# A change to a kernel

A Trainium2 kernel in Tile for eight cores. Each change is traced through the code before it is run; then its result is given, and at the end why.

## The inputs

From the reference program:

~~~python
D_MODEL = 1024
BATCH = 1
SEQ = 1024
DEPTH = 1
DEC_BATCH = 1
DEC_SEQ = 1024
PAST_LEN = 128
D_MIX = D_MODEL
MLA_HEADS = 4
NOPE_DIM = 128
ROPE_DIM = 64
V_DIM = 128
QK_DIM = NOPE_DIM + ROPE_DIM
Q_LORA = 256
KV_LORA = 128
ROPE_THETA = 10000.0
Q_BLOCK = 128
MLA_WIDTH = MLA_HEADS * V_DIM
FOURIER_WIDTH = D_MIX - MLA_WIDTH
F_GROUPS = 8
F_GROUP_DIM = FOURIER_WIDTH // F_GROUPS
D_IN = Q_LORA + KV_LORA + ROPE_DIM + FOURIER_WIDTH
D_FF = int(math.ceil(8 * D_MODEL / 3 / 256) * 256)
N_MOD = 6
EPS = 1e-6
kernel_name = "hybrid_mla_fnet_adaln_encoder"
_drawn_inputs = setup_float32
def setup_float32(seed: int = 0) -> dict:
    key = jax.random.key(0)
    ks = jax.random.split(key, 24)
    f32 = jnp.float32
    def nrm(k, shape, fan_in, mult=1.0):
        return jax.random.normal(k, shape, f32) * (mult * fan_in ** -0.5)
    def gain(k, shape):
        return 1.0 + 0.05 * jax.random.normal(k, shape, f32)
    return {
        "x_prompt": jax.random.normal(ks[0], (BATCH, SEQ, D_MODEL), f32),
        "x_sample": jax.random.normal(ks[1], (DEC_BATCH, DEC_SEQ, D_MODEL), f32),
        "c_prompt": jax.random.normal(ks[2], (BATCH, D_MODEL), f32),
        "c_sample": jax.random.normal(ks[3], (DEC_BATCH, D_MODEL), f32),
        "w_ada": nrm(ks[4], (DEPTH, D_MODEL, N_MOD * D_MODEL), D_MODEL, 0.5),
        "b_ada": 0.02 * jax.random.normal(ks[5], (DEPTH, N_MOD * D_MODEL), f32),
        "g_mix": gain(ks[6], (DEPTH, D_MODEL)),
        "w_in": nrm(ks[7], (DEPTH, D_MODEL, D_IN), D_MODEL),
        "g_q_lat": gain(ks[8], (DEPTH, Q_LORA)),
        "w_uq": nrm(ks[9], (DEPTH, Q_LORA, MLA_HEADS * QK_DIM), Q_LORA),
        "g_kv_lat": gain(ks[10], (DEPTH, KV_LORA)),
        "w_ukv": nrm(ks[11], (DEPTH, KV_LORA, MLA_HEADS * (NOPE_DIM + V_DIM)), KV_LORA),
        "w_four": nrm(ks[12], (DEPTH, F_GROUPS, F_GROUP_DIM, F_GROUP_DIM), F_GROUP_DIM),
        "w_out": nrm(ks[13], (DEPTH, D_MIX, D_MODEL), D_MIX),
        "g_ffn": gain(ks[14], (DEPTH, D_MODEL)),
        "w_gate": nrm(ks[15], (DEPTH, D_MODEL, D_FF), D_MODEL),
        "w_up": nrm(ks[16], (DEPTH, D_MODEL, D_FF), D_MODEL),
        "w_down": nrm(ks[17], (DEPTH, D_FF, D_MODEL), D_FF),
        "g_final": gain(ks[18], (D_MODEL,)),
    }
def setup_float32(seed=0):
    import zlib
    import numpy as np
    out = dict(_drawn_inputs(seed))
    spreads = {}
    factors = {'b_ada': 2.799,
     'g_mix': 6.41,
     'g_q_lat': 8.0,
     'w_uq': 3.144,
     'g_kv_lat': 8.0,
     'g_ffn': 3.898}
    for name, (base, spread) in spreads.items():
        noise = np.random.default_rng([zlib.crc32(name.encode()), seed]).standard_normal(out[name].shape)
        drawn = base * np.exp(spread * noise) if base else spread * noise
        out[name] = __import__('jax').numpy.asarray(drawn.astype(out[name].dtype))
    for name, factor in factors.items():
        out[name] = (out[name] * factor).astype(out[name].dtype)
    return out
def setup_inputs():
    return {k: jnp.asarray(v).astype(jnp.bfloat16) for k, v in setup_float32(0).items()}
~~~

## The kernel

This version passes the check below. Parts that the changes do not touch are left out, as marked.

~~~python
import math
import ml_dtypes
import numpy as np
import concourse.bass as bass
import concourse.tile as tile
from concourse import mybir
from concourse.libnrt import PhysicalAddress, get_dma_mask_from_physical, logical_to_physical_core_id
BF = mybir.dt.bfloat16
F32 = mybir.dt.float32
H = mybir.dt.float16
I32 = mybir.dt.int32
AF = mybir.ActivationFunctionType
ALU = mybir.AluOpType
AX = mybir.AxisListType
EPS = 1e-6
GROUP = [list(range(8))]
ALL8 = ("core_a", "core_b", "hbm")
NF = 22
SC = 1.0 / math.sqrt(192.0)
def input_shard_spec():
    return {
        "x_prompt": (None, ALL8, None),
        "x_sample": (None, ALL8, None),
        "c_prompt": (None, ALL8),
        "c_sample": (None, ALL8),
        "w_ada": (None, ALL8, None),
        "w_four": (None, ("core_b", "hbm"), None, None),
    }
def _consts():
# ... lines 30 to 35 left out
    to = two_pi * np.outer(n, ko)
    tab = np.concatenate([np.cos(te), np.sin(te)[:, :256], np.cos(to), np.sin(to)], axis=1)
    tab = np.concatenate([tab, np.zeros((512, 1))], axis=1)
    tab = tab.reshape(4, 128, 1026).transpose(1, 0, 2)
# ... lines 40 to 60 left out
        tab=np.ascontiguousarray(tab).astype(np.float16),
# ... lines 62 to 64 left out
def kernel(tc, ins, outs):
    nc = tc.nc
    K = {k: nc.inline_tensor(v, name="cst_" + k) for k, v in _consts().items()}
    V, A, G, T = nc.vector, nc.scalar, nc.gpsimd, nc.tensor
    KB = 1024
    with tc.sbuf_pool(name="sb", bufs=1) as sb, \
            tc.sbuf_pool(name="wk", bufs=2) as wk, \
            tc.sbuf_pool(name="mm", bufs=1) as mm, \
            tc.tile_pool(name="dr", bufs=1, space=bass.MemoryType.DRAM) as dr, \
            tc.psum_pool(name="psa", bufs=2) as psa, \
            tc.psum_pool(name="psb", bufs=4) as psb:
        def big():
            return psa.tile([128, 1024], F32, name="big", tag="big")
        def small(shape=(128, 512), dt=F32):
            return psb.tile(list(shape), dt, name="small", tag="small")
        size_of = {BF: 2, H: 2, F32: 4}
        cur = [0]
        def at(off, name, shape, dt):
            n = size_of[dt]
            for d in shape[1:]:
                n *= d
            cur[0] = off + (n + 31) // 32 * 32
            return mm.tile(list(shape), dt, name=name, offset=off)
        def nxt(name, shape, dt):
            return at(cur[0], name, shape, dt)
        wada = at(32 * KB, "wada", [128, 6144], BF)
        hT = at(44 * KB, "hT", [128, 8, 2, 128], H)
        win = at(16 * KB, "win", [128, 8, 960], BF)
# ... lines 93 to 104 left out
        tab = at(64 * KB, "tab", [128, 4, 1026], H)
# ... lines 106 to 108 left out
        fs = nxt("fs", [128, 8, 128], H)
        fa = nxt("fa", [128, 8, 128], H)
        uv = nxt("uv", [128, 2, 4, 128], H)
        pq = nxt("pq", [128, 2, 514], H)
        ys = nxt("ys", [128, 8, 128], H)
# ... lines 114 to 116 left out
        abm = nxt("abm", [128, 3, 128], H)
        cs = nxt("cs", [128, 3, 128], H)
        assert cur[0] <= 92 * KB, cur[0]
        vta = at(92 * KB, "vta", [128, 8, 256], H)
        wk_s = at(100 * KB, "wk_s", [128, 4, 256], H)
        qab = nxt("qab", [128, 4, 2, 128], H)
        qpe = nxt("qpe", [128, 2, 2, 128], H)
        ya = nxt("ya", [128, 8, 128], H)
        qsw = nxt("qsw", [128, 2, 2, 128], H)
        assert cur[0] <= 108 * KB, cur[0]
        wout = at(108 * KB, "wout", [128, 8, 1024], BF)
# ... lines 128 to 131 left out
        PE_, SP_ = mybir.EngineType.PE, mybir.EngineType.SP
        order_cm = tc.manual_schedule(engines={PE_, SP_, mybir.EngineType.DVE, mybir.EngineType.Activation})
        order_cm.__enter__()
        def after(ins, dep):
            tc.add_manual_dep(ins.ins, dep.ins.name, mybir.DependencyInfo(mybir.DependencyClass.Sync, mybir.DependencyReason.DATA), reason="paced load")
            return ins
        pool_last = [None]
        def pool_chain(ins):
            if pool_last[0] is not None:
                tc.add_manual_dep(ins.ins, pool_last[0].ins.name, mybir.DependencyInfo(mybir.DependencyClass.NoSync, mybir.DependencyReason.DATA), reason="pool order")
            pool_last[0] = ins
            return ins
        def marker():
            t = wk.tile([1, 8], F32, name="mark", tag="mark", bufs=8)
            return pool_chain(G.memset(t[:], 0.0))
        def exchange(dst, src, pat, stream):
            with tc.collective(replica_groups=GROUP, shared_outs=[dst], sems=1, stream=stream) as cx:
                inc = cx.remote_dma_broadcast_einops(dst, src, remote_sem=cx.sems[0], **{pat[0]: pat[1]})
                cx.wait_inc(cx.sems[0], inc, acquire=[dst])
            pool_chain(cx.last_trigger)
            return marker()
        def rroot2(ss, n):
            ms = wk.tile([128, 1], F32, name="ms", tag="ms1", bufs=4)
            r = wk.tile([128, 1], F32, name="r", tag="r1", bufs=4)
            add = ss[:, 0:1]
            for j in range(1, ss.shape[1] - 1):
                t = wk.tile([128, 1], F32, name="msp", tag="msp", bufs=4)
                pool_chain(G.tensor_tensor(t[:], add, ss[:, j:j + 1], ALU.add))
                add = t[:]
            pool_chain(G.tensor_scalar(ms[:], ss[:, ss.shape[1] - 1:], add, n * EPS, ALU.add, ALU.add))
            pool_chain(G.tensor_tensor(r[:], ms[:], nhalf[:, 0:1], ALU.pow))
            return r
        def rroot(ss, n, width):
            r = wk.tile([128, width], F32, name="r", tag=f"r{width}", bufs=4)
            ms = wk.tile([128, width], F32, name="ms", tag=f"ms{width}", bufs=4)
            pool_chain(G.tensor_scalar(ms[:], ss, n * EPS, None, ALU.add))
            pool_chain(G.tensor_tensor(r[:], ms[:], nhalf[:, 0:width], ALU.pow))
            return r
        c2 = sb.tile([128, 2], BF, name="c2")
        nc.sync.dma_start(c2[:, 0:1], ins["c_prompt"][:].rearrange("o p -> p o"))
        nc.scalar.dma_start(c2[:, 1:2], ins["c_sample"][:].rearrange("o p -> p o"))
        ids = sb.tile([128, 256], H, name="ids")
        idb, idt = ids[:, 0:128].bitcast(BF), ids[:, 128:256]
        nhalf = sb.tile([128, 2], F32, name="nhalf")
        V.memset(nhalf[:], -0.5)
        V.memset(stg[:], 0.0)
        V.memset(pq[:, 1, 512:514], 0.0)
        V.memset(w4[:], 0.0)
        for lo in range(0, 2048, 1024):
            nc.sync.dma_start(wada[:, lo:lo + 1024], ins["w_ada"][0][:, lo:lo + 1024])
        nc.sync.dma_start(xs[:, 0, :], ins["x_prompt"][0])
        nc.sync.dma_start(ids[:], K["ident"][:])
# ... lines 184 to 188 left out
        for row, nm, nr in ((0, "g_mix", 8), (19, "b_ada", 48), (18, "g_kv_lat", 1), (8, "g_ffn", 8), (16, "g_q_lat", 2)):
# ... lines 190 to 193 left out
        warm = sb.tile([1, 8], F32, name="warm")
        V.memset(warm[:], 0.0)
        A.activation(warm[:], warm[:], AF.Tanh)
        wsrc = ins["w_in"][0].rearrange("(k p) f -> p k f", p=128)
        def load_win(lo, hi, step):
            return [nc.sync.dma_start(win[:, k:k + step, lo:hi], wsrc[:, k:k + step, lo:hi]) for k in range(0, 8, step)]
        th = sb.tile([128, 2], F32, name="th")
        A.activation(th[:], c2[:], AF.Tanh, scale=0.5)
        scv = sb.tile([128, 2], H, name="scv")
        V.scalar_tensor_tensor(scv[:], th[:], 1.0, c2[:], ALU.add, ALU.mult)
        def matvec_psum(cts):
            p = small((128, 2 * len(cts)))
            for i, ct in enumerate(cts):
                T.matmul(p[:, 2 * i:2 * i + 2], lhsT=wada[:, ct * 128:(ct + 1) * 128], rhs=scv[:], start=True, stop=True)
            return p
        def matvec_copy(p, nm):
            m = sb.tile([128, p.shape[1]], F32, name=nm)
            V.tensor_scalar(m[:], p[:], 0.5, None, ALU.mult)
            return m
        def gather_cols(m):
            allm = sb.tile([128, 8, m.shape[1]], F32, name="all" + m.name)
            trig = exchange(allm[:], m[:], ("repeat", "R p f -> S p R f"), m.name)
            return allm, trig
        def total(allm):
            s = sb.tile([128, allm.shape[2] // 2, 2], F32, name="sum" + allm.name)
            V.tensor_reduce(s[:].rearrange("p a b -> p (a b)"), allm[:].rearrange("p r f -> p f r"), AX.X, ALU.add)
            return s
        def dummy(n):
            p = small()
            for _ in range(n):
                T.matmul(p[:], lhsT=idt, rhs=wada[:, 0:512], start=True, stop=True)
        ssx = sb.tile([128, 2], F32, name="ssx")
        rx = []
        def x_scale(s):
            jnk = wk.tile([128, 1024], BF, name="jnk", tag="jnk", bufs=1)
            A.activation(jnk[:], xs[:, s, :], AF.Square, accum_out=ssx[:, s:s + 1])
            rx.append(rroot(ssx[:, s:s + 1], 1024.0, 1))
# ... lines 231 to 235 left out
        for lo in (3072, 4096, 2048, 5120):
# ... lines 237 to 251 left out
        def finish_mod(s, bcols, gcol, nm):
            sh = sb.tile([128, 16, 2], F32, name="mb" + nm)
            V.tensor_tensor(sh[:], s[:], bcols.unsqueeze(2).to_broadcast([128, 16, 2]), ALU.add)
            a = sb.tile([128, 8, 2], F32, name="a" + nm)
            V.scalar_tensor_tensor(a[:], sh[:, 8:16, :], 1.0, gcol.unsqueeze(2).to_broadcast([128, 8, 2]), ALU.add, ALU.mult)
            return a, sh
        def x_scaled(s):
            xn = wk.tile([128, 1024], H, name="xn", tag="xn")
            V.tensor_scalar(xn[:], xs[:, s, :], rx[s][:], 32.0, ALU.mult, ALU.mult)
            return xn
        def x_turn(xn):
            p = small((128, 8, 128), H)
            for k in range(8):
                T.transpose(p[:, k, :], xn[:, k * 128:(k + 1) * 128], idt)
            return p
# ... lines 267 to 269 left out
        colv = sb.tile([128, 128], F32, name="colv")
# ... lines 271 to 289 left out
        gqs = sb.tile([128, 2], F32, name="gqs")
        V.tensor_scalar(gqs[:], gq, 16.0 * SC, None, ALU.mult)
        zkv = small((128, 2, 192))
        for s in range(2):
            for k in range(8):
                T.matmul(zkv[:, s, :], lhsT=hT[:, k, s, :], rhs=win[:, k, 256:448], start=(k == 0), stop=(k == 7))
        ssk = sb.tile([128, 2], F32, name="ssk")
        for s in range(2):
            jnk = wk.tile([128, 1024], BF, name="jnk", tag="jnk", bufs=1)
            A.activation(jnk[:, 0:128], zkv[:, s, 0:128], AF.Square, accum_out=ssk[:, s:s + 1])
        rkv = rroot(ssk[:], 128.0, 2)
        def zf(s):
            p = small()
            for k in range(8):
                T.matmul(p[:], lhsT=hT[:, k, s, :], rhs=win[:, k, 448:960], start=(k == 0), stop=(k == 7))
            dst = fs[:, 4 * s:4 * s + 4, :].rearrange("p a b -> p (a b)")
            if s == 0:
                A.activation(dst, p[:], AF.Copy)
            else:
                V.tensor_copy(dst, p[:])
        zq = small((128, 2, 256))
        for s in range(2):
            for k in range(8):
                T.matmul(zq[:, s, :], lhsT=hT[:, k, s, :], rhs=win[:, k, 0:256], start=(k == 0), stop=(k == 7))
        V.tensor_tensor(kt1[:], zkv[:, :, 128:192], rk[:, 0:64].unsqueeze(1).to_broadcast([128, 2, 64]), ALU.mult)
        V.tensor_tensor(kt2[:, :, 0:32], zkv[:, :, 160:192], rk[:, 64:96].unsqueeze(1).to_broadcast([128, 2, 32]), ALU.mult)
        V.tensor_tensor(kt2[:, :, 32:64], zkv[:, :, 128:160], rk[:, 96:128].unsqueeze(1).to_broadcast([128, 2, 32]), ALU.mult)
        for d in range(2):
            V.tensor_tensor(kvn[:, 1, :, d * 64:d * 64 + 64], kt1[:], kt2[:], ALU.add)
        for s in range(2):
            V.tensor_scalar(kvn[:, 0, s, :], zkv[:, s, 0:128], rkv[:, s:s + 1], math.sqrt(128.0), ALU.mult, ALU.mult)
# ... lines 321 to 330 left out
        ssq = sb.tile([128, 2], F32, name="ssq")
        for s in range(2):
            jnk = wk.tile([128, 1024], BF, name="jnk", tag="jnk", bufs=1)
            A.activation(jnk[:, 0:256], zq[:, s, :], AF.Square, accum_out=ssq[:, s:s + 1])
        rq_ = rroot(ssq[:], 256.0, 2)
        kvT_p = small((128, 4, 128), H)
        for s in range(2):
            for j in range(2):
                T.transpose(kvT_p[:, 2 * s + j, :], kvn[:, j, s, :], idt)
        V.tensor_copy(kvs[:], kvT_p[:].rearrange("p a b -> p (a b)"))
        trigk = exchange(kva[:], kvs[:], ("repeat", "R p f -> S p R f"), "kva")
        kv4 = kva[:].rearrange("p r (a b) -> p r a b", a=4)
        zf(0)
        for hp in range(2):
            p2 = small((128, 2, 2, 128))
            for i in range(2):
                for k in range(2):
                    T.matmul(p2[:, k, i, :], lhsT=tr[hp][:, 2 * i + k, :], rhs=tr[hp][:, 4 + i, :], start=True, stop=True)
            A.activation(amat[:, :, 2 * hp:2 * hp + 2, :], p2[:], AF.Copy)
        for s in range(2):
            V.tensor_scalar(qn[:, s, :], zq[:, s, :], rq_[:, s:s + 1], None, ALU.mult)
        exchange(vta[:], kvn[:, 0].rearrange("p s f -> p (s f)"), ("repeat", "R p f -> S p R f"), "vta")
        qT_p = small((128, 2, 2, 128), H)
        for s in range(2):
            for k in range(2):
# ... lines 356 to 360 left out
        all2, _ = gather_cols(m2)
# ... lines 362 to 389 left out
        x2 = sb.tile([128, 2, 1024], F32, name="x2")
        h2T = sb.tile([128, 8, 2, 128], H, name="h2T")
        aT = sb.tile([128, NF, 2, 128], BF, name="aT")
        gab = sb.tile([128, 2, 2, 1024], H, name="gab")
        sps = {}
        prs, pts, rls, ons = {}, {}, {}, [None, None]
        def scores(u):
            s, h = divmod(u, 4)
            sp = big()
            bp = 64 * (h % 2)
            for half in range(2):
                T.matmul(sp[:, half * 512:(half + 1) * 512], lhsT=qab[:, h, s, :], rhs=kv4[:, 4 * half:4 * half + 4, 2 * s, :], start=True, stop=False)
            for half in range(2):
                lo = bp if u < 2 else 64 * half
                q = qpe if lo == bp else qsw
                T.matmul(sp[:, half * 512:(half + 1) * 512], lhsT=q[lo:lo + 64, h // 2, s, :], rhs=kv4[lo:lo + 64, 4 * half:4 * half + 4, 2 * s + 1, :], start=False, stop=True)
            sps[u] = sp
        def soft(u):
            sp = sps[u]
            nb = wk.tile([128, 1], F32, name="nb", tag="nb", bufs=4)
            V.tensor_reduce(nb[:], sp[:], AX.X, ALU.max, negate=True)
            pr = wk.tile([128, 1024], H, name="pr", tag="pr", bufs=2)
            ls = wk.tile([128, 1], F32, name="ls", tag="ls", bufs=8)
            A.activation(pr[:], sp[:], AF.Exp, bias=nb[:], accum_out=ls[:])
            prs[u] = pr
            rls[u] = ls
        def transposes(u):
            tp = small((128, 8, 128), H)
            for r in range(8):
                T.transpose(tp[:, r, :], prs[u][:, r * 128:(r + 1) * 128], idt)
            pt = wk.tile([128, 8, 128], H, name="pt", tag="pt", bufs=2)
            if u % 2 == 0:
                V.tensor_copy(pt[:], tp[:])
            else:
                A.activation(pt[:], tp[:], AF.Copy)
            pts[u] = pt
        def pv(u):
            s, h = divmod(u, 4)
            if h == 0:
                ons[s] = wk.tile([128, 4, 128], H, name="on", tag="on", bufs=2)
            o = small((128, 128))
            for r in range(8):
                T.matmul(o[:], lhsT=pts[u][:, r, :], rhs=vta[:, r, s * 128:(s + 1) * 128], start=(r == 0), stop=(r == 7))
            rl = wk.tile([128, 1], F32, name="rl", tag="rl", bufs=4)
            V.reciprocal(rl[:], rls[u][:])
            V.tensor_scalar(ons[s][:, h, :], o[:], rl[:], None, ALU.mult)
        yTs, oTs = [None, None], [None, None]
        def turn(s):
            p = small((128, 4, 128), H)
            for h in range(4):
                T.transpose(p[:, h, :], ons[s][:, h, :], idt)
            oTs[s] = wk.tile([128, 4, 128], H, name="oT", tag="oT", bufs=2)
            V.tensor_copy(oTs[s][:], p[:])
        def values(s):
            p = small((128, 4, 128))
            for h in range(4):
                T.matmul(p[:, h, :], lhsT=wk_s[:, h, 128:256], rhs=oTs[s][:, h, :], start=True, stop=True)
            yT = wk.tile([128, 4, 128], H, name="yT", tag="yT", bufs=2)
            A.activation(yT[:], p[:], AF.Copy)
            yTs[s] = yT
        ss2 = [sb.tile([128, 2], F32, name=f"ss2{s}") for s in range(2)]
        def project(s, half):
            o = small()
            c = slice(half * 512, (half + 1) * 512)
            for k in range(8):
                lh = ya[:, 4 * s + k, :] if k < 4 else yTs[s][:, k - 4, :]
                kk = k + 4 if k < 4 else k - 4
                T.matmul(o[:], lhsT=lh, rhs=wout[:, kk, c], start=(k == 0), stop=(k == 7))
            V.tensor_tensor(x2[:, s, c], o[:], gab[:, 0, s, c], ALU.mult)
            V.tensor_tensor(x2[:, s, c], x2[:, s, c], xs[:, s, c], ALU.add)
            jnk = wk.tile([128, 1024], BF, name="jnk", tag="jnk", bufs=1)
            A.activation(jnk[:, 0:512], x2[:, s, c], AF.Square, accum_out=ss2[s][:, half:half + 1])
        xns = [None, None]
        def norm2_x(s):
            r2 = rroot2(ss2[s][:], 1024.0)
            xns[s] = wk.tile([128, 1024], H, name="xn", tag="xn")
            V.tensor_scalar(xns[s][:], x2[:, s, :], r2[:], 32.0, ALU.mult, ALU.mult)
        def norm2(s):
            xn = xns[s]
            for half in range(2):
                p = small((128, 4, 128), H)
                for j in range(4):
                    k = 4 * half + j
                    T.transpose(p[:, j, :], xn[:, k * 128:(k + 1) * 128], idt)
                for j in range(4):
                    k = 4 * half + j
                    if half == 0:
                        A.activation(h2T[:, k, s, :], p[:, j, :], AF.Identity, scale=a2[:, k, s:s + 1], bias=b2[:, k, s:s + 1])
                    else:
                        V.tensor_scalar(h2T[:, k, s, :], p[:, j, :], a2[:, k, s:s + 1], b2[:, k, s:s + 1], ALU.mult, ALU.add)
        def fourier_a():
            for (src, lo, n, dst) in (
                (0, 0, 257, pq[:, 0, 0:514:2]),
                (0, 257, 256, pq[:, 1, 0:512:2]),
                (1, 513, 256, pq[:, 0, 1:512:2]),
                (1, 769, 256, pq[:, 1, 1:512:2]),
            ):
                p = small()
                for j in range(4):
                    T.matmul(p[:, 0:n], lhsT=uv[:, src, j, :], rhs=tab[:, j, lo:lo + n], start=(j == 0), stop=(j == 3))
                if src == 0:
                    A.activation(dst, p[:, 0:n], AF.Copy)
                else:
                    V.tensor_copy(dst, p[:, 0:n])
        def fourier_b():
            for half in range(2):
                p = small()
                if half == 0:
                    rp, rs_ = pq[:, 0, 0:512], pq[:, 1, 0:512]
                else:
                    rp, rs_ = pq[:, 0, 512:0:-1], pq[:, 1, 512:0:-1]
                T.matmul(p[:], lhsT=abm[:, 0, :], rhs=rp, start=True, stop=False)
                T.matmul(p[:], lhsT=abm[:, 2 if half == 0 else 1, :], rhs=rs_, start=False, stop=True)
                A.activation(ys[:, 4 * half:4 * half + 4, :].rearrange("p a b -> p (a b)"), p[:], AF.Copy)
            trigy = exchange(ya[:], ys[:], ("rearrange", "R p S f -> S p R f"), "ya")
        NCH = 11
        gsrc = ins["w_gate"][0].rearrange("(k p) f -> p k f", p=128)
        usrc = ins["w_up"][0].rearrange("(k p) f -> p k f", p=128)
        wd = [None] * NF
        def load_wd(lo, hi):
            for f in range(lo, hi):
                wd[f] = mm.tile([128, 1024], BF, name=f"wd{f}", offset=(88 + 2 * f) * KB)
                for h in range(2):
                    nc.sync.dma_start(wd[f][:, h * 512:(h + 1) * 512], ins["w_down"][0, f * 128:(f + 1) * 128, h * 512:(h + 1) * 512])
        sgs = {}
        def ffn_in(s, f0, wi):
            n = min(4, NF - f0)
            p = small()
            for i in range(n):
                for k in range(8):
                    T.matmul(p[:, i * 128:(i + 1) * 128], lhsT=gu[(f0 + i) // 2][:, wi, k, ((f0 + i) % 2) * 128:((f0 + i) % 2 + 1) * 128], rhs=h2T[:, k, s, :], start=(k == 0), stop=(k == 7))
            return p, n * 128
        def gate(s, f0):
            gp, w = ffn_in(s, f0, 0)
            t = wk.tile([128, 512], F32, name="tg", tag="tg")
            A.activation(t[:, 0:w], gp[:, 0:w], AF.Tanh, scale=0.5)
            sg = wk.tile([128, 512], H, name="sg", tag="sg")
            V.scalar_tensor_tensor(sg[:, 0:w], t[:, 0:w], 1.0, gp[:, 0:w], ALU.add, ALU.mult)
            sgs[s, f0] = sg
        def up(s, f0):
            p, w = ffn_in(s, f0, 1)
            V.tensor_tensor(aT[:, f0:f0 + w // 128, s, :], sgs[s, f0][:, 0:w].rearrange("p (a b) -> p a b", b=128), p[:, 0:w].rearrange("p (a b) -> p a b", b=128), ALU.mult)
        def gate_up(s, f0):
            gate(s, f0)
            up(s, f0)
        def finish2():
            mb = sb.tile([128, 32, 2], F32, name="mb2")
            mf = mb[:].rearrange("p a b -> p (a b)")
            h4 = sb.tile([128, 4, 64], F32, name="h4")
            pool_chain(G.tensor_tensor(h4[:], all2[:, 0:4, :], all2[:, 4:8, :], ALU.add))
            pool_chain(G.tensor_tensor(h4[:, 0:2], h4[:, 0:2, :], h4[:, 2:4, :], ALU.add))
            pool_chain(G.tensor_tensor(mf, h4[:, 0, :], h4[:, 1, :], ALU.add))
            pool_chain(G.tensor_tensor(mb[:], mb[:], bada[:, 16:48].unsqueeze(2).to_broadcast([128, 32, 2]), ALU.add))
            a = sb.tile([128, 8, 2], F32, name="a2")
            gac = sb.tile([128, 2, 2, 8], H, name="gac")
            pool_chain(G.tensor_copy(gac[:, 0], mb[:, 0:8, :].rearrange("p c s -> p s c")))
            pool_chain(G.tensor_scalar(gac[:, 1], mb[:, 24:32, :].rearrange("p c s -> p s c"), 0.5, None, ALU.mult))
            pool_chain(G.tensor_tensor(a[:], mb[:, 16:24, :], gffn.unsqueeze(2).to_broadcast([128, 8, 2]), ALU.mult))
            pool_chain(G.tensor_tensor(a[:], a[:], gffn.unsqueeze(2).to_broadcast([128, 8, 2]), ALU.add))
            return a, mb[:, 8:16, :], gac
        def gate_rows(gac):
            p = small((32, 128), H)
            T.transpose(p[:], gac[:].rearrange("p i s c -> p (i s c)"), idt)
            gr = sb.tile([32, 128], H, name="gr")
            V.tensor_copy(gr[:], p[:])
            gd = dr.tile([32, 128], H, name="gd")
            pool_chain(G.dma_start(gd[:], gr[:]))
            for i in range(2):
                row = gd[16 * i:16 * i + 16, :].rearrange("a b -> (a b)").rearrange("(o d) -> o d", o=1)
                pool_chain(G.dma_start(gab[:, i].rearrange("p s d -> p (s d)"), row.to_broadcast([128, 2048])))
        scores(0)
        scores(1)
        soft(0)
        soft(1)
        zf(1)
        exchange(fa[:], fs[:], ("rearrange", "R p S f -> S p R f"), "fa")
        transposes(0)
        scores(2)
        a2, b2, gac = finish2()
        soft(2)
        transposes(1)
        pv(0)
        scores(3)
        pv(1)
        soft(3)
        gate_rows(gac)
        V.tensor_tensor(uv[:, 0], fa[:, 0:4, :], fa[:, 4:8, :], ALU.add)
        V.tensor_tensor(uv[:, 1], fa[:, 0:4, :], fa[:, 4:8, :], ALU.subtract)
        transposes(2)
        scores(4)
        fourier_a()
        soft(4)
        transposes(3)
        pv(2)
        scores(5)
        soft(5)
        fourier_b()
        gu = [mm.tile([128, 2, 8, 256], BF, name=f"gu{j}", offset=8 * KB * j) for j in range(NCH)]
        for j in range(NCH):
            for i, sr in enumerate((gsrc, usrc)):
                for k in range(0, 8, 2):
                    nc.sync.dma_start(gu[j][:, i, k:k + 2, :], sr[:, k:k + 2, j * 256:(j + 1) * 256])
        pv(3)
        transposes(4)
        scores(6)
        turn(0)
        soft(6)
        pv(4)
        values(0)
        transposes(5)
        scores(7)
        pv(5)
        soft(7)
        project(0, 0)
        transposes(6)
        project(0, 1)
        pv(6)
        transposes(7)
        norm2_x(0)
        pv(7)
        turn(1)
        values(1)
        project(1, 0)
        norm2(0)
        project(1, 1)
        gate(0, 0)
        up(0, 0)
        norm2_x(1)
        gate(0, 4)
        norm2(1)
        up(0, 4)
        gate_up(0, 8)
        for f0 in range(12, NF, 4):
            gate_up(0, f0)
        load_wd(0, NF)
        gfin = sb.tile([128, 1024], BF, name="gfin")
        nc.sync.dma_start(gfin[:], ins["g_final"][:].rearrange("(o d) -> o d", o=1).to_broadcast([128, 1024]))
        for f0 in range(0, NF, 4):
            gate_up(1, f0)
        gf32 = sb.tile([128, 1024], BF, name="gf32")
        V.tensor_scalar(gf32[:], gfin[:], 32.0, None, ALU.mult)
        NOUT = 4
        def deliver(fo, yo, nm):
# ... lines 633 to 649 left out
        for s in range(2):
            fo = mm.tile([128, NOUT, 8, 1024 // NOUT], BF, name=f"fo{s}", offset=16 * KB * s)
            pool_chain(G.memset(fo[:].rearrange("p q r f -> p (q r f)"), 0.0))
            fos.append(fo)
        PIECES = ((0, 512), (512, 384), (896, 128))
        def down(s):
            ss = wk.tile([128, 3], F32, name="ss3", tag="ss3")
            xg = mm.tile([128, 1024], F32, name=f"xg{s}", offset=132 * KB)
            for i, (lo, w) in enumerate(PIECES):
# ... lines 659 to 662 left out
                t = wk.tile([128, 512], F32, name="tm", tag="tg")
                V.tensor_tensor(t[:, 0:w], o[:, 0:w], gab[:, 1, s, c], ALU.mult)
                V.tensor_tensor(x2[:, s, c], t[:, 0:w], x2[:, s, c], ALU.add)
                jnk = wk.tile([128, 1024], BF, name="jnk", tag="jnk", bufs=1)
# ... lines 667 to 669 left out
            yo = wk.tile([128, 1024], BF, name="yo", tag="xn")
# ... lines 671 to 681 left out
~~~

## The check

Each version is built for the chip and then run in the instruction-level simulator with its race detector on. The run must end, and the outputs must be finite and agree with the reference within bounds. A version can fail by a data race, a semaphore race, a deadlock, NaN or inf, wrong values, a read of memory that it has not written, or a refusal by the build. The simulator fills memory that was never written with NaN and refuses most reads of bytes that still belong to an earlier tile. Tile gives a tile its slot at its first write; tiles of one tag take their slots in the order in which the code first writes them, while other ready work may be reordered; a deadlock over slots is found when the kernel is built. The race detector takes semaphore waits and drains, with what follows from them, as order. Queue order serves between TensorE's matmuls and transposes, except in the row-tile case below; on another engine it does not order a compute instruction's write after an earlier compute instruction's read, whatever the distance. It also counts as data races, when nothing orders them, two engines on one PSUM bank and 32-partition quadrant, reads included; two matmuls from different row tiles of one tiling mode into one bank and quadrant; and two Pool instructions in which different Q7 cores both read or both write the same 16 partitions, the cores being counted from each operand's start partition. A wait on an engine's compute instruction covers its earlier compute instructions. Most reads of SBUF or PSUM bytes last written under another tensor's name are refused, padding included.

## Change 1, to the kernel above

~~~diff
--- before.py
+++ after.py
@@ -17,6 +17,7 @@
 ALL8 = ("core_a", "core_b", "hbm")
 NF = 22
 SC = 1.0 / math.sqrt(192.0)
+ON_ACT = ('C1', 'C2', 'C4', 'C5', 'C6', 'fc1', 'fc2', 'fc3', 'gc', 'hh11', 'oc0', 'yc0', 'yc1', 'ys1', 'zfc0', 'zfc1')
 def input_shard_spec():
     return {
         "x_prompt": (None, ALL8, None),
@@ -167,6 +168,11 @@
             pool_chain(G.tensor_scalar(ms[:], ss, n * EPS, None, ALU.add))
             pool_chain(G.tensor_tensor(r[:], ms[:], nhalf[:, 0:width], ALU.pow))
             return r
+        def copy(n, dst, src):
+            if n in ON_ACT:
+                A.activation(dst, src, AF.Copy)
+            else:
+                V.tensor_copy(dst, src)
         c2 = sb.tile([128, 2], BF, name="c2")
         nc.sync.dma_start(c2[:, 0:1], ins["c_prompt"][:].rearrange("o p -> p o"))
         nc.scalar.dma_start(c2[:, 1:2], ins["c_sample"][:].rearrange("o p -> p o"))
@@ -298,15 +304,13 @@
             jnk = wk.tile([128, 1024], BF, name="jnk", tag="jnk", bufs=1)
             A.activation(jnk[:, 0:128], zkv[:, s, 0:128], AF.Square, accum_out=ssk[:, s:s + 1])
         rkv = rroot(ssk[:], 128.0, 2)
+        zfp = {}
         def zf(s):
-            p = small()
+            zfp[s] = small()
             for k in range(8):
-                T.matmul(p[:], lhsT=hT[:, k, s, :], rhs=win[:, k, 448:960], start=(k == 0), stop=(k == 7))
-            dst = fs[:, 4 * s:4 * s + 4, :].rearrange("p a b -> p (a b)")
-            if s == 0:
-                A.activation(dst, p[:], AF.Copy)
-            else:
-                V.tensor_copy(dst, p[:])
+                T.matmul(zfp[s][:], lhsT=hT[:, k, s, :], rhs=win[:, k, 448:960], start=(k == 0), stop=(k == 7))
+        def zf_copy(s):
+            copy(f"zfc{s}", fs[:, 4 * s:4 * s + 4, :].rearrange("p a b -> p (a b)"), zfp[s][:])
         zq = small((128, 2, 256))
         for s in range(2):
             for k in range(8):
@@ -341,6 +345,7 @@
         trigk = exchange(kva[:], kvs[:], ("repeat", "R p f -> S p R f"), "kva")
         kv4 = kva[:].rearrange("p r (a b) -> p r a b", a=4)
         zf(0)
+        zf_copy(0)
         for hp in range(2):
             p2 = small((128, 2, 2, 128))
             for i in range(2):
@@ -404,59 +409,66 @@
                 q = qpe if lo == bp else qsw
                 T.matmul(sp[:, half * 512:(half + 1) * 512], lhsT=q[lo:lo + 64, h // 2, s, :], rhs=kv4[lo:lo + 64, 4 * half:4 * half + 4, 2 * s + 1, :], start=False, stop=True)
             sps[u] = sp
-        def soft(u):
-            sp = sps[u]
-            nb = wk.tile([128, 1], F32, name="nb", tag="nb", bufs=4)
-            V.tensor_reduce(nb[:], sp[:], AX.X, ALU.max, negate=True)
-            pr = wk.tile([128, 1024], H, name="pr", tag="pr", bufs=2)
-            ls = wk.tile([128, 1], F32, name="ls", tag="ls", bufs=8)
-            A.activation(pr[:], sp[:], AF.Exp, bias=nb[:], accum_out=ls[:])
-            prs[u] = pr
-            rls[u] = ls
+        nbs, tps, pvs = {}, {}, {}
+        def maxes(u):
+            nbs[u] = wk.tile([128, 1], F32, name="nb", tag="nb", bufs=8)
+            V.tensor_reduce(nbs[u][:], sps[u][:], AX.X, ALU.max, negate=True)
+        def exps(u):
+            prs[u] = wk.tile([128, 1024], H, name="pr", tag="pr", bufs=2)
+            rls[u] = wk.tile([128, 1], F32, name="ls", tag="ls", bufs=8)
+            A.activation(prs[u][:], sps[u][:], AF.Exp, bias=nbs[u][:], accum_out=rls[u][:])
         def transposes(u):
-            tp = small((128, 8, 128), H)
+            tps[u] = small((128, 8, 128), H)
             for r in range(8):
-                T.transpose(tp[:, r, :], prs[u][:, r * 128:(r + 1) * 128], idt)
-            pt = wk.tile([128, 8, 128], H, name="pt", tag="pt", bufs=2)
-            if u % 2 == 0:
-                V.tensor_copy(pt[:], tp[:])
-            else:
-                A.activation(pt[:], tp[:], AF.Copy)
-            pts[u] = pt
+                T.transpose(tps[u][:, r, :], prs[u][:, r * 128:(r + 1) * 128], idt)
+        def copies(u):
+            pts[u] = wk.tile([128, 8, 128], H, name="pt", tag="pt", bufs=2)
+            copy(f"C{u}", pts[u][:], tps[u][:])
         def pv(u):
+            s = u // 4
+            pvs[u] = small((128, 128))
+            for r in range(8):
+                T.matmul(pvs[u][:], lhsT=pts[u][:, r, :], rhs=vta[:, r, s * 128:(s + 1) * 128], start=(r == 0), stop=(r == 7))
+        def scaled(u):
             s, h = divmod(u, 4)
-            if h == 0:
+            if ons[s] is None:
                 ons[s] = wk.tile([128, 4, 128], H, name="on", tag="on", bufs=2)
-            o = small((128, 128))
-            for r in range(8):
-                T.matmul(o[:], lhsT=pts[u][:, r, :], rhs=vta[:, r, s * 128:(s + 1) * 128], start=(r == 0), stop=(r == 7))
             rl = wk.tile([128, 1], F32, name="rl", tag="rl", bufs=4)
             V.reciprocal(rl[:], rls[u][:])
-            V.tensor_scalar(ons[s][:, h, :], o[:], rl[:], None, ALU.mult)
+            V.tensor_scalar(ons[s][:, h, :], pvs[u][:], rl[:], None, ALU.mult)
         yTs, oTs = [None, None], [None, None]
+        pp = {}
         def turn(s):
-            p = small((128, 4, 128), H)
+            pp["tu", s] = small((128, 4, 128), H)
             for h in range(4):
-                T.transpose(p[:, h, :], ons[s][:, h, :], idt)
+                T.transpose(pp["tu", s][:, h, :], ons[s][:, h, :], idt)
+        def turn_copy(s):
             oTs[s] = wk.tile([128, 4, 128], H, name="oT", tag="oT", bufs=2)
-            V.tensor_copy(oTs[s][:], p[:])
+            copy(f"oc{s}", oTs[s][:], pp["tu", s][:])
         def values(s):
-            p = small((128, 4, 128))
+            pp["va", s] = small((128, 4, 128))
             for h in range(4):
-                T.matmul(p[:, h, :], lhsT=wk_s[:, h, 128:256], rhs=oTs[s][:, h, :], start=True, stop=True)
-            yT = wk.tile([128, 4, 128], H, name="yT", tag="yT", bufs=2)
-            A.activation(yT[:], p[:], AF.Copy)
-            yTs[s] = yT
+                T.matmul(pp["va", s][:, h, :], lhsT=wk_s[:, h, 128:256], rhs=oTs[s][:, h, :], start=True, stop=True)
+        def values_copy(s):
+            yTs[s] = wk.tile([128, 4, 128], H, name="yT", tag="yT", bufs=2)
+            copy(f"yc{s}", yTs[s][:], pp["va", s][:])
         ss2 = [sb.tile([128, 2], F32, name=f"ss2{s}") for s in range(2)]
-        def project(s, half):
-            o = small()
+        def project(s, half, part):
             c = slice(half * 512, (half + 1) * 512)
-            for k in range(8):
-                lh = ya[:, 4 * s + k, :] if k < 4 else yTs[s][:, k - 4, :]
-                kk = k + 4 if k < 4 else k - 4
-                T.matmul(o[:], lhsT=lh, rhs=wout[:, kk, c], start=(k == 0), stop=(k == 7))
-            V.tensor_tensor(x2[:, s, c], o[:], gab[:, 0, s, c], ALU.mult)
+            if part == 0:
+                pp["o", s, half] = small()
+            o = pp["o", s, half]
+            for k in range(4):
+                lh, kk = (ya[:, 4 * s + k, :], k + 4) if part == 0 else (yTs[s][:, k, :], k)
+                T.matmul(o[:], lhsT=lh, rhs=wout[:, kk, c], start=(part == 0 and k == 0), stop=(part == 1 and k == 3))
+        def gated(s, half):
+            c = slice(half * 512, (half + 1) * 512)
+            V.tensor_tensor(x2[:, s, c], pp["o", s, half][:], gab[:, 0, s, c], ALU.mult)
+        def residual(s, half):
+            c = slice(half * 512, (half + 1) * 512)
             V.tensor_tensor(x2[:, s, c], x2[:, s, c], xs[:, s, c], ALU.add)
+        def squares(s, half):
+            c = slice(half * 512, (half + 1) * 512)
             jnk = wk.tile([128, 1024], BF, name="jnk", tag="jnk", bufs=1)
             A.activation(jnk[:, 0:512], x2[:, s, c], AF.Square, accum_out=ss2[s][:, half:half + 1])
         xns = [None, None]
@@ -464,44 +476,45 @@
             r2 = rroot2(ss2[s][:], 1024.0)
             xns[s] = wk.tile([128, 1024], H, name="xn", tag="xn")
             V.tensor_scalar(xns[s][:], x2[:, s, :], r2[:], 32.0, ALU.mult, ALU.mult)
-        def norm2(s):
-            xn = xns[s]
-            for half in range(2):
-                p = small((128, 4, 128), H)
-                for j in range(4):
-                    k = 4 * half + j
-                    T.transpose(p[:, j, :], xn[:, k * 128:(k + 1) * 128], idt)
-                for j in range(4):
-                    k = 4 * half + j
-                    if half == 0:
-                        A.activation(h2T[:, k, s, :], p[:, j, :], AF.Identity, scale=a2[:, k, s:s + 1], bias=b2[:, k, s:s + 1])
-                    else:
-                        V.tensor_scalar(h2T[:, k, s, :], p[:, j, :], a2[:, k, s:s + 1], b2[:, k, s:s + 1], ALU.mult, ALU.add)
-        def fourier_a():
-            for (src, lo, n, dst) in (
-                (0, 0, 257, pq[:, 0, 0:514:2]),
-                (0, 257, 256, pq[:, 1, 0:512:2]),
-                (1, 513, 256, pq[:, 0, 1:512:2]),
-                (1, 769, 256, pq[:, 1, 1:512:2]),
-            ):
-                p = small()
-                for j in range(4):
-                    T.matmul(p[:, 0:n], lhsT=uv[:, src, j, :], rhs=tab[:, j, lo:lo + n], start=(j == 0), stop=(j == 3))
-                if src == 0:
-                    A.activation(dst, p[:, 0:n], AF.Copy)
+        def norm2_t(s, half):
+            pp["nt", s, half] = small((128, 4, 128), H)
+            for j in range(4):
+                k = 4 * half + j
+                T.transpose(pp["nt", s, half][:, j, :], xns[s][:, k * 128:(k + 1) * 128], idt)
+        def norm2_h(s, half):
+            p = pp["nt", s, half]
+            for j in range(4):
+                k = 4 * half + j
+                if f"hh{s}{half}" in ON_ACT:
+                    A.activation(h2T[:, k, s, :], p[:, j, :], AF.Identity, scale=a2[:, k, s:s + 1], bias=b2[:, k, s:s + 1])
                 else:
-                    V.tensor_copy(dst, p[:, 0:n])
-        def fourier_b():
-            for half in range(2):
-                p = small()
-                if half == 0:
-                    rp, rs_ = pq[:, 0, 0:512], pq[:, 1, 0:512]
-                else:
-                    rp, rs_ = pq[:, 0, 512:0:-1], pq[:, 1, 512:0:-1]
-                T.matmul(p[:], lhsT=abm[:, 0, :], rhs=rp, start=True, stop=False)
-                T.matmul(p[:], lhsT=abm[:, 2 if half == 0 else 1, :], rhs=rs_, start=False, stop=True)
-                A.activation(ys[:, 4 * half:4 * half + 4, :].rearrange("p a b -> p (a b)"), p[:], AF.Copy)
-            trigy = exchange(ya[:], ys[:], ("rearrange", "R p S f -> S p R f"), "ya")
+                    V.tensor_scalar(h2T[:, k, s, :], p[:, j, :], a2[:, k, s:s + 1], b2[:, k, s:s + 1], ALU.mult, ALU.add)
+        DFT = (
+            (0, 0, 257, pq[:, 0, 0:514:2]),
+            (0, 257, 256, pq[:, 1, 0:512:2]),
+            (1, 513, 256, pq[:, 0, 1:512:2]),
+            (1, 769, 256, pq[:, 1, 1:512:2]),
+        )
+        def half_sums(i):
+            V.tensor_tensor(uv[:, i], fa[:, 0:4, :], fa[:, 4:8, :], (ALU.add, ALU.subtract)[i])
+        def fourier_a(i):
+            src, lo, n, _ = DFT[i]
+            p = pp["fa", i] = small()
+            for j in range(4):
+                T.matmul(p[:, 0:n], lhsT=uv[:, src, j, :], rhs=tab[:, j, lo:lo + n], start=(j == 0), stop=(j == 3))
+        def fourier_ac(i):
+            _, _, n, dst = DFT[i]
+            copy(f"fc{i}", dst, pp["fa", i][:, 0:n])
+        def fourier_b(half):
+            p = pp["fb", half] = small()
+            if half == 0:
+                rp, rs_ = pq[:, 0, 0:512], pq[:, 1, 0:512]
+            else:
+                rp, rs_ = pq[:, 0, 512:0:-1], pq[:, 1, 512:0:-1]
+            T.matmul(p[:], lhsT=abm[:, 0, :], rhs=rp, start=True, stop=False)
+            T.matmul(p[:], lhsT=abm[:, 2 if half == 0 else 1, :], rhs=rs_, start=False, stop=True)
+        def fourier_bc(half):
+            copy(f"ys{half}", ys[:, 4 * half:4 * half + 4, :].rearrange("p a b -> p (a b)"), pp["fb", half][:])
         NCH = 11
         gsrc = ins["w_gate"][0].rearrange("(k p) f -> p k f", p=128)
         usrc = ins["w_up"][0].rearrange("(k p) f -> p k f", p=128)
@@ -511,7 +524,7 @@
                 wd[f] = mm.tile([128, 1024], BF, name=f"wd{f}", offset=(88 + 2 * f) * KB)
                 for h in range(2):
                     nc.sync.dma_start(wd[f][:, h * 512:(h + 1) * 512], ins["w_down"][0, f * 128:(f + 1) * 128, h * 512:(h + 1) * 512])
-        sgs = {}
+        sgs, gps, ups, tgs = {}, {}, {}, {}
         def ffn_in(s, f0, wi):
             n = min(4, NF - f0)
             p = small()
@@ -519,19 +532,27 @@
                 for k in range(8):
                     T.matmul(p[:, i * 128:(i + 1) * 128], lhsT=gu[(f0 + i) // 2][:, wi, k, ((f0 + i) % 2) * 128:((f0 + i) % 2 + 1) * 128], rhs=h2T[:, k, s, :], start=(k == 0), stop=(k == 7))
             return p, n * 128
+        def gate_t(s, f0):
+            gp, w = gps[s, f0]
+            t = tgs[s, f0] = wk.tile([128, 512], F32, name="tg", tag="tg")
+            A.activation(t[:, 0:w], gp[:, 0:w], AF.Tanh, scale=0.5)
+        def gate_s(s, f0):
+            gp, w = gps[s, f0]
+            sgs[s, f0] = wk.tile([128, 512], H, name="sg", tag="sg")
+            V.scalar_tensor_tensor(sgs[s, f0][:, 0:w], tgs[s, f0][:, 0:w], 1.0, gp[:, 0:w], ALU.add, ALU.mult)
         def gate(s, f0):
-            gp, w = ffn_in(s, f0, 0)
-            t = wk.tile([128, 512], F32, name="tg", tag="tg")
-            A.activation(t[:, 0:w], gp[:, 0:w], AF.Tanh, scale=0.5)
-            sg = wk.tile([128, 512], H, name="sg", tag="sg")
-            V.scalar_tensor_tensor(sg[:, 0:w], t[:, 0:w], 1.0, gp[:, 0:w], ALU.add, ALU.mult)
-            sgs[s, f0] = sg
+            gps[s, f0] = ffn_in(s, f0, 0)
         def up(s, f0):
-            p, w = ffn_in(s, f0, 1)
+            ups[s, f0] = ffn_in(s, f0, 1)
+        def act(s, f0):
+            p, w = ups[s, f0]
             V.tensor_tensor(aT[:, f0:f0 + w // 128, s, :], sgs[s, f0][:, 0:w].rearrange("p (a b) -> p a b", b=128), p[:, 0:w].rearrange("p (a b) -> p a b", b=128), ALU.mult)
         def gate_up(s, f0):
             gate(s, f0)
+            gate_t(s, f0)
+            gate_s(s, f0)
             up(s, f0)
+            act(s, f0)
         def finish2():
             mb = sb.tile([128, 32, 2], F32, name="mb2")
             mf = mb[:].rearrange("p a b -> p (a b)")
@@ -548,77 +569,161 @@
             pool_chain(G.tensor_tensor(a[:], a[:], gffn.unsqueeze(2).to_broadcast([128, 8, 2]), ALU.add))
             return a, mb[:, 8:16, :], gac
         def gate_rows(gac):
-            p = small((32, 128), H)
+            p = pp["gt"] = small((32, 128), H)
             T.transpose(p[:], gac[:].rearrange("p i s c -> p (i s c)"), idt)
+        def gate_rows_out():
             gr = sb.tile([32, 128], H, name="gr")
-            V.tensor_copy(gr[:], p[:])
+            copy("gc", gr[:], pp["gt"][:])
             gd = dr.tile([32, 128], H, name="gd")
             pool_chain(G.dma_start(gd[:], gr[:]))
-            for i in range(2):
-                row = gd[16 * i:16 * i + 16, :].rearrange("a b -> (a b)").rearrange("(o d) -> o d", o=1)
-                pool_chain(G.dma_start(gab[:, i].rearrange("p s d -> p (s d)"), row.to_broadcast([128, 2048])))
-        scores(0)
-        scores(1)
-        soft(0)
-        soft(1)
-        zf(1)
-        exchange(fa[:], fs[:], ("rearrange", "R p S f -> S p R f"), "fa")
-        transposes(0)
-        scores(2)
-        a2, b2, gac = finish2()
-        soft(2)
-        transposes(1)
-        pv(0)
-        scores(3)
-        pv(1)
-        soft(3)
-        gate_rows(gac)
-        V.tensor_tensor(uv[:, 0], fa[:, 0:4, :], fa[:, 4:8, :], ALU.add)
-        V.tensor_tensor(uv[:, 1], fa[:, 0:4, :], fa[:, 4:8, :], ALU.subtract)
-        transposes(2)
-        scores(4)
-        fourier_a()
-        soft(4)
-        transposes(3)
-        pv(2)
-        scores(5)
-        soft(5)
-        fourier_b()
-        gu = [mm.tile([128, 2, 8, 256], BF, name=f"gu{j}", offset=8 * KB * j) for j in range(NCH)]
-        for j in range(NCH):
+            gate_row(gd, 0)
+            return gd
+        def gate_row(gd, i):
+            row = gd[16 * i:16 * i + 16, :].rearrange("a b -> (a b)").rearrange("(o d) -> o d", o=1)
+            pool_chain(G.dma_start(gab[:, i].rearrange("p s d -> p (s d)"), row.to_broadcast([128, 2048])))
+        gu = {j: mm.tile([128, 2, 8, 256], BF, name=f"gu{j}", offset=8 * KB * j) for j in range(2)}
+        for j in range(2):
             for i, sr in enumerate((gsrc, usrc)):
                 for k in range(0, 8, 2):
-                    nc.sync.dma_start(gu[j][:, i, k:k + 2, :], sr[:, k:k + 2, j * 256:(j + 1) * 256])
+                    d = nc.sync.dma_start(gu[j][:, i, k:k + 2, :], sr[:, k:k + 2, j * 256:(j + 1) * 256])
+        scores(1)
+        scores(0)
+        maxes(1)
+        maxes(0)
+        exps(1)
+        zf(1)
+        exps(0)
+        scores(2)
+        zf_copy(1)
+        exchange(fa[:], fs[:], ("rearrange", "R p S f -> S p R f"), "fa")
+        a2, b2, gac = finish2()
+        transposes(1)
+        transposes(0)
+        copies(1)
+        scores(3)
+        maxes(2)
+        copies(0)
+        maxes(3)
+        pv(1)
+        pv(0)
+        scaled(0)
+        exps(2)
+        exps(3)
+        scores(4)
+        half_sums(0)
+        transposes(2)
+        fourier_a(0)
+        scaled(1)
+        half_sums(1)
+        fourier_a(1)
+        fourier_a(3)
+        fourier_ac(0)
+        copies(2)
+        fourier_ac(1)
+        transposes(3)
+        fourier_a(2)
+        maxes(4)
+        fourier_ac(3)
+        scores(5)
+        copies(3)
+        fourier_ac(2)
+        exps(4)
+        gate_rows(gac)
+        gd = gate_rows_out()
+        maxes(5)
+        fourier_b(1)
+        fourier_b(0)
         pv(3)
         transposes(4)
+        fourier_bc(1)
+        pv(2)
+        fourier_bc(0)
+        trigy = exchange(ya[:], ys[:], ("rearrange", "R p S f -> S p R f"), "ya")
+        gu.update({j: mm.tile([128, 2, 8, 256], BF, name=f"gu{j}", offset=8 * KB * j) for j in range(2, NCH)})
+        for j in range(2, NCH):
+            for i, sr in enumerate((gsrc, usrc)):
+                for k in range(0, 8, 2):
+                    d = nc.sync.dma_start(gu[j][:, i, k:k + 2, :], sr[:, k:k + 2, j * 256:(j + 1) * 256])
+                    if i + k == 0 and j == 2:
+                        after(d, trigy)
+        exps(5)
+        scaled(3)
+        scaled(2)
+        scores(7)
+        copies(4)
+        turn(0)
         scores(6)
-        turn(0)
-        soft(6)
-        pv(4)
+        turn_copy(0)
         values(0)
         transposes(5)
-        scores(7)
+        pv(4)
+        project(0, 1, 0)
+        maxes(7)
+        values_copy(0)
+        project(0, 1, 1)
+        maxes(6)
+        scaled(4)
+        gated(0, 1)
+        exps(7)
+        project(0, 0, 0)
+        exps(6)
+        residual(0, 1)
+        project(0, 0, 1)
+        copies(5)
+        gated(0, 0)
+        transposes(6)
+        transposes(7)
         pv(5)
-        soft(7)
-        project(0, 0)
-        transposes(6)
-        project(0, 1)
+        residual(0, 0)
+        copies(7)
+        squares(0, 1)
+        copies(6)
+        scaled(5)
         pv(6)
-        transposes(7)
+        pv(7)
+        squares(0, 0)
+        scaled(6)
+        scaled(7)
         norm2_x(0)
-        pv(7)
         turn(1)
+        turn_copy(1)
+        norm2_t(0, 1)
+        norm2_t(0, 0)
         values(1)
-        project(1, 0)
-        norm2(0)
-        project(1, 1)
+        norm2_h(0, 1)
+        project(1, 0, 0)
+        project(1, 1, 0)
+        norm2_h(0, 0)
+        values_copy(1)
+        project(1, 0, 1)
+        project(1, 1, 1)
         gate(0, 0)
+        gate(0, 8)
+        gated(1, 0)
+        gated(1, 1)
+        residual(1, 0)
+        residual(1, 1)
+        gate_t(0, 0)
+        gate(0, 4)
+        up(0, 8)
+        squares(1, 1)
+        gate_t(0, 8)
+        gate_s(0, 0)
+        gate_t(0, 4)
+        up(0, 4)
+        gate_row(gd, 1)
+        gate_s(0, 8)
+        gate_s(0, 4)
+        act(0, 8)
+        squares(1, 0)
         up(0, 0)
         norm2_x(1)
-        gate(0, 4)
-        norm2(1)
-        up(0, 4)
-        gate_up(0, 8)
+        norm2_t(1, 1)
+        act(0, 4)
+        act(0, 0)
+        norm2_h(1, 1)
+        norm2_t(1, 0)
+        norm2_h(1, 0)
         for f0 in range(12, NF, 4):
             gate_up(0, f0)
         load_wd(0, NF)
~~~

### Trace

1. Hunks in the diff's order.
 - `ON_ACT` and `copy(n, dst, src)`: choose Activation or Vector for each PSUM evacuation.
 - `zf` split into `zf` and `zf_copy`: one `small` bank, destination `fs`.
 - `soft` becomes `maxes` and `exps` (`nb` bufs 8, `pr` bufs 2, `ls` bufs 8). `transposes`, `copies`, `pv`, `scaled` are split (`small`, `pt` bufs 2, `on`, `rl`).
 - `turn`, `values`, `project`, `norm2`, `fourier_a`, `fourier_b` are split into a PE part and an evacuation part (`small`, 4 slots).
 - `gate`/`up` become `gate`, `gate_t`, `gate_s`, `up`, `act` (`small`, `tg`, `sg`).
 - `gate_rows` is split, and the second row DMA becomes `gate_row(gd, 1)`.
 - `gu` 0 and 1 (bytes 0 to 16 KB of `mm`) load earlier; `gu` 2 to 10 wait on `trigy`.
 - The main sequence is rewritten; engine orders follow the code for PE, SP, DVE and Activation through `manual_schedule`.

2. Copies by engine. The names found in `ON_ACT` put C1, C2, C4, C5, C6, fc1 to fc3, gc, oc0, yc0, yc1, ys1, zfc0, zfc1 on Activation; C0, C3, C7, fc0, ys0, oc1 go to Vector. Sources are PSUM, destinations SBUF. The Trainium skill's PSUM page lets both engines read PSUM at any dtype, so fp16 transposes may be read by either. `hh11` alone uses `A.activation(... AF.Identity ...)`. All of these operands are legal.

3. Score banks (`big`, 2 slots). First writes go 1, 0, 2, 3, 4, 5, 7, 6. `scores(2)` needs `exps(1)`, `scores(3)` needs `exps(0)`, `scores(4)` needs `exps(2)`, `scores(7)` needs `exps(4)`, `scores(6)` needs `exps(5)`. Activation runs exps 1, 0, zfc1, C1, exps 2, 3, C2, fc1, fc3, fc2, exps 4, gc, ys1, exps 5. Each needed exp, with the `maxes` before it on Vector, depends on no later PE work. The row tiles: `lo = bp if u < 2 else 64 * half` keeps one 64-row tile per bank, and a slot is reused only after its exp. No cycle here.

4. `pr` and `pt` (2 slots each). `pr` order 1, 0, 2, 3, 4, 5, 7, 6: `exps(2)` waits for `transposes(1)`, `exps(7)` for `transposes(4)`, `exps(6)` for `transposes(5)`, all earlier on PE. `pt` order 1, 0, 2, 3, 4, 5, 7, 6: `copies(2)` waits for `pv(1)`, `copies(4)` for `pv(3)`, `copies(7)` for `pv(4)`, `copies(6)` for `pv(5)`. `pv(5)` stands on PE before `pv(6)`, so `copies(6)` is not waiting on its own consumer.

5. `small` (4 slots), with tile n taken to wait for tile n-4, numbered from `zf(1)`=1: t1=2, t0=3, pv1=4, pv0=5, t2=6, fa0=7, fa1=8, fa3=9, t3=10, fa2=11, gt=12, fb1=13, fb0=14, pv3=15, t4=16, pv2=17, turn0=18, va0=19, t5=20, pv4=21.
 - First trips: pv0 waits zfc1; t2 waits C1; fa0 waits C0; fa1 waits `scaled(1)`, after `half_sums(0)` on Vector, which needs only `fa`.
 - Middle: fb1 waits fc3 and reads all of `pq`; fc2 follows fc3 on Activation and needs fa2, already issued. turn0 waits ys0.
 - Later: `transposes(6)` waits `copies(5)`, behind exps 7 and 6, whose scores are earlier. `pv(5)` waits `gated(0, 1)`, which needs `project(0, 1, 1)`, earlier on PE.
 The ring clears up to the FFN part.

6. Early `gu`. Is anything at bytes 0 to 16 KB still read after the new load? The definitions at those offsets lie in left-out lines. The reads moved behind the load are `hT` (44 KB), `win` (16 KB), `tab`, `fs`, `fa`, `uv`, `pq`, `abm` (64 KB and up), all outside. `kva`, `vta`, `xs`, `wout` were already read after the `gu` loads before. Nothing printed conflicts. `after(d, trigy)` makes SP wait for a Pool marker, and to reach that marker Pool needs nothing from SP's later loads.

7. `gate_row(gd, 1)` moves later on Pool, behind the first row's DMA and `norm2_x(0)`'s arithmetic. It writes `gab[:, 1]`, whose printed reader is in `down`, after it. Closed.

8. The FFN part, `small` slots: va1=32, o10=33, o11=34, g00=35, g08=36, g04=37, up08=38, up04=39, up00=40. g04 waits `gated(1, 0)`; up08 waits `gated(1, 1)`; up04 waits the release of g00, that is `gate_t(0, 0)` and `gate_s(0, 0)`; up00 waits g08's readers, `gate_t(0, 8)` and `gate_s(0, 8)`. These can proceed.

9. `tg` (2 slots, since `wk` has `bufs=2` and no override). Order: t(0,0), t(0,8), t(0,4). `gate_t(0, 4)` on Activation waits for `gate_s(0, 0)` on Vector, which needs `gate_t(0, 0)` and the residuals before it. Available.

10. `sg` likewise: `sgs[s, f0] = wk.tile([128, 512], H, name="sg", tag="sg")` takes the pool's `bufs=2`. Writers are `gate_s`, readers `act`, both on Vector. The code's Vector order there is:
 - `gate_s(0, 0)`: first tile, slot 0.
 - `gate_s(0, 8)`: second tile, slot 1.
 - `gate_s(0, 4)`: third tile, needs a free slot.
 - `act(0, 8)`: last reader of the second tile.
 - `norm2_x(1)`'s Vector multiply, then `act(0, 4)`.
 - `act(0, 0)`: last reader of the first tile.
 At the third write, slot 0 is held until `act(0, 0)` and slot 1 until `act(0, 8)`. Both readers are behind `gate_s(0, 4)` on the same engine.

11. Could Vector run `act(0, 8)` before `gate_s(0, 4)`? `order_cm = tc.manual_schedule(engines={PE_, SP_, mybir.EngineType.DVE, mybir.EngineType.Activation})` is entered near the top and no printed line leaves it before this point, so DVE keeps the code's order. Does another engine free a slot? Nothing else reads `sg`. The old `gate(0, 0)`, `up(0, 0)`, `gate(0, 4)`, `up(0, 4)` sequence never had more than two live `sg` tiles; the new one has three. The wait is on instructions that come after it in its own queue, a cycle on every schedule.

12. After that point: `gate_up` for f0 of 12 and up uses `sg` one at a time, and `norm2_t(1, 1)` and `norm2_t(1, 0)` need `norm2_x(1)`, itself behind the stuck write. Nothing there breaks the cycle.

13. Weighing. The printed reads and slot rings elsewhere close, with the early `gu` load resting partly on left-out offsets. The `sg` tag holds three live tiles in two slots, in a fixed Vector order, which is certain. A deadlock over slots is found when the kernel is built, before any data could be wrong. The forecast is a deadlock at `gate_s(0, 4)`.

Verdict before the run: it deadlocks (chance of passing: 3 in 100).

### Result

The version deadlocked.

~~~text
concourse.bass_interp.DeadlockException: Deadlock detected!
Tile sg_1272 (needed by I-1273, InstTensorScalarPtr from kernel.py::542) is waiting for a slot of tag 'sg' (without tag= or offset=, a tile's tag is its name) of pool 'wk' (bufs=2); all of that tag's slots are held by sg_1232, sg_1270.
Tile fo0_1981 (needed by I-1982, InstMemset from kernel.py::757) is waiting for a slot of tag 'offset=0 bytes=16384 bufs=1 align_bytes=32' of pool 'mm' (bufs=1); live tiles on the bytes of that tag's free slots: gu0_552, gu1_553.
If the tiles on a line above must be live at the same time, raise bufs= for their tag or give some of them another tag.
If tiles on the same bytes must be live at the same time, give one of them other bytes, for example with offset= or a larger ring window.
Core 0, ins I-1274, InstTensorTensor from kernel.py::549 deadlocked waiting for instruction I-1273, InstTensorScalarPtr from kernel.py::542 to start in instruction I-1274
Core 0, ins I-1315, InstTensorScalarPtr from kernel.py::478 deadlocked waiting for instruction I-1274, InstTensorTensor from kernel.py::549 to start in instruction I-1315
Core 0, ins I-1317, InstMatmult from kernel.py::483 deadlocked waiting for instruction I-1315, InstTensorScalarPtr from kernel.py::478 to complete in instruction I-1317
Core 0, ins I-1318, InstMatmult from kernel.py::483 deadlocked waiting for instruction I-1315, InstTensorScalarPtr from kernel.py::478 to complete in instruction I-1318
Core 0, ins I-1318, InstMatmult from kernel.py::483 deadlocked waiting for instruction I-1317, InstMatmult from kernel.py::483 to start in instruction I-1318
Core 0, ins I-1319, InstMatmult from kernel.py::483 deadlocked waiting for instruction I-1318, InstMatmult from kernel.py::483 to start in instruction I-1319
Core 0, ins I-1320, InstMatmult from kernel.py::483 deadlo
~~~

## Trying a fix

Step 10 found this fault. `gate_s(0, 4)` is I-1273, wanting sg_1272; sg_1232 and sg_1270 belong to `gate_s(0, 0)` and `gate_s(0, 8)`. I-1274 is `act(0, 8)`, queued behind it. A slot must be released first; moving `act(0, 8)` up does so without more SBUF.

~~~diff
--- before.py
+++ after.py
@@ -714,6 +714,6 @@
         gate_row(gd, 1)
         gate_s(0, 8)
+        act(0, 8)
         gate_s(0, 4)
-        act(0, 8)
         squares(1, 0)
         up(0, 0)
~~~

`act(0, 8)` needs `gate_s(0, 8)` and `up(0, 8)`; the latter's bank waits only for `gated(1, 1)`, earlier on Vector. It then frees the second `sg` slot, so at most two stay live. `up(0, 4)` and `up(0, 0)` still get banks from the first two gates. No space is added, and the fo0 line should vanish with the blocked FFN. A hidden race or conflict with a left-out tile remains possible but less likely. Chance of passing: 88 in 100.

The patched version passed the check.

The pass bears out the `sg` cycle and cures it for the check: a reader of one tile now runs before the third is written, so at most two are live in two slots. It gives up only the later place of `act(0, 8)`; the rest of the change stands. No other place needs mending. Whether three slots would fit was not tried, and the patched version was not run on a chip.

## Why change 1 failed

What decides the case is the tag's two slots, from `wk`'s `bufs=2`, set against a Vector order fixed by `tc.manual_schedule`. Before the change, each `gate` was followed by its `up`, which read the `sg` tile before the next `gate` wrote one, so one tile was live at a time.

On a chip. The build stops while the instructions are being ordered, so no program exists and nothing reaches a chip.

The trace in hindsight. The forecast was right. Steps 10 and 11 decided it: three `sg` tiles live in two slots, with the order held by `manual_schedule`. Step 5 overstates one read: `fourier_b(1)` takes `512:0:-1`, so columns 0 and 513 of `pq` are left out, though it still depends on all four copies. Recounting the 40 `small` tiles from `zf(1)` gives the trace's numbers, and the `big`, `pr` and `tg` rings agree too.

Step 6 rested partly on left-out offsets. Its list of the reads moved behind the load leaves out `ys`, which the `ya` exchange reads; `ys` also lies above 64 KB, so the step's conclusion stands. The deadlock did not test it; the patched version keeps the early load of `gu` 0 and 1 and passed, so that load did no harm in the check. The trace did not foresee the message's `fo0` line, which follows from the `sg` cycle.

To carry over. When a fused write-and-read pair is split and reordered under a fixed engine order, list each tag's first writes and last readers, on whichever engine they run. If all of the tag's `bufs` slots are held and every tile in them has a reader that must run after the next first write, through a queue's fixed order or through a dependency, the build finds a deadlock.
